# A change to a kernel

A Trainium2 kernel in raw Bass. Each change is traced through the code before it is run; then its result is given, and at the end why.

## The inputs

From the reference program:

~~~python
D_MODEL = 1024
BATCH = 1
SEQ = 256
DEPTH = 2
CONV_CH = D_MODEL // 2
CONV_WIDTH = 31
NSA_HEADS = 8
NSA_KV_HEADS = 2
HEAD_DIM = (D_MODEL // 2) // NSA_HEADS
CMP_BLOCK = 32
CMP_STRIDE = 16
CMP_HIDDEN = 256
SEL_BLOCK = 64
SEL_TOP_N = 16
WINDOW = 512
Q_BLOCK = 128
FORCE_SCORE = 1e4
SHORT_CONV_WIDTH = 3
MEM_LEN = 256
XA_HEADS = 4
XA_HEAD_DIM = D_MODEL // XA_HEADS
N_GROUPS = 4
EXPERTS_PER_GROUP = 8
N_EXPERTS = N_GROUPS * EXPERTS_PER_GROUP
EXPERT_HIDDEN = D_MODEL // 2
EXPERT_TOP_K = 2
DISPATCH_ROWS = 256
DN_ALPHA = (2 * DEPTH) ** 0.25
DN_BETA = (8 * DEPTH) ** -0.25
LN_EPS = 1e-5
NEG_INF = -1e30
KV_COLS = NSA_KV_HEADS * HEAD_DIM
EVEN_SPLIT_SIZES = (CONV_CH, CONV_CH, NSA_HEADS * HEAD_DIM, KV_COLS, KV_COLS, KV_COLS, KV_COLS, KV_COLS, KV_COLS, 3 * NSA_HEADS)
EVEN_IN_COLS = sum(EVEN_SPLIT_SIZES)
kernel_name = 'hybrid_conformer_nsa_shortconv_hmoe'
~~~

The reference program's inputs, by name, type and shape:

~~~text
x: float32 [1, 256, 1024]
mem: float32 [1, 256, 1024]
mem_wk: float32 [1024, 1024]
mem_wv: float32 [1024, 1024]
ev_w_in: float32 [1, 1024, 2328]
ev_conv_w: float32 [1, 31, 512]
ev_conv_b: float32 [1, 512]
ev_cnorm_g: float32 [1, 512]
ev_cnorm_b: float32 [1, 512]
ev_cmp_pe_k: float32 [1, 32, 64]
ev_cmp_w1_k: float32 [1, 2048, 256]
ev_cmp_w2_k: float32 [1, 256, 64]
ev_cmp_pe_v: float32 [1, 32, 64]
ev_cmp_w1_v: float32 [1, 2048, 256]
ev_cmp_w2_v: float32 [1, 256, 64]
ev_w_out: float32 [1, 1024, 1024]
od_w_in: float32 [1, 1024, 3072]
od_conv_w: float32 [1, 3, 1024]
od_w_out: float32 [1, 1024, 1024]
ln_mix_g: float32 [2, 1024]
ln_mix_b: float32 [2, 1024]
xa_wq: float32 [2, 1024, 1024]
xa_wo: float32 [2, 1024, 1024]
ln_xa_g: float32 [2, 1024]
ln_xa_b: float32 [2, 1024]
moe_wg: float32 [2, 1024, 4]
moe_bg: float32 [2, 4]
moe_we: float32 [2, 1024, 4, 8]
moe_be: float32 [2, 4, 8]
moe_w1: float32 [2, 32, 1024, 512]
moe_w3: float32 [2, 32, 1024, 512]
moe_w2: float32 [2, 32, 512, 1024]
ln_ffn_g: float32 [2, 1024]
ln_ffn_b: float32 [2, 1024]
~~~

## The kernel

This version passes the check below. Parts that the changes do not touch are left out, as marked.

~~~python
from contextlib import ExitStack
import concourse.bass as bass
from concourse import mybir
F32 = mybir.dt.float32
BF16 = mybir.dt.bfloat16
U32 = mybir.dt.uint32
I32 = mybir.dt.int32
ACT = mybir.ActivationFunctionType
ALU = mybir.AluOpType
AX = mybir.AxisListType.X
P = 128
D = 1024
S = 256
TT = S // P
KC = D // P
DEPTH = 2
# ... lines 17 to 21 left out
HD = (D // 2) // HEADS
CMP_STRIDE = 16
NCMP = (S - 32) // CMP_STRIDE + 1
XH = 4
# ... lines 26 to 35 stand in the diff
GELU_A = 0.044715
GELU_B = 0.7978845608028654
LN_COUNT = 3 * DEPTH
C_CB, C_CG, C_CN, C_OD, C_PK, C_PV, C_ALL = 0, 4, 8, 12, 36, 52, 68
class Steps:
    def __init__(self, eng, sem):
        self.eng, self.sem, self.n = eng, sem, 0
    def mark(self, ins):
        ins.then_inc(self.sem, 1)
        self.n += 1
        return self.n
    def wait(self, n=None):
        self.eng.wait_ge(self.sem, self.n if n is None else n)
    def do(self, ins):
        self.mark(ins)
        self.wait()
def program(nc, T, out):
    ctx = ExitStack()
    with ctx:
        def sb(name, shape, dt=F32):
            return ctx.enter_context(nc.sbuf_tensor(name, shape, dt))
        def sem(name):
            return ctx.enter_context(nc.semaphore(name))
        ring = sb("ring", [P, RING, 4096])
# ... lines 60 to 64 left out
        mem_kT = sb("mem_kT", [P, KC, S])
        mem_v = sb("mem_v", [P, TT, D])
        gb = sb("gb", [P, 2, D])
# ... lines 68 to 74 stand in the diff
        probT = sb("probT", [P, 2, 2, TT, S])
        z = prob[:, 0:1, :, :].rearrange("p o a (b s) -> p (o a) b s", b=2)
        ghid, gtmp = probT[0:64, 0, 0, 0, :], probT[0:64, 0, 0, 1, :]
# ... lines 78 to 86 left out
        ident = sb("ident", [P, P])
# ... lines 88 to 95 left out
        zero16 = sb("zero16", [P, 512], BF16)
        half = sb("half", [P, TT])
        iota = sb("iota", [P, CAP])
        eps = sb("eps", [P, 1])
        round_caps = sb("round_caps", [P, ROUNDS - 1])
# ... lines 101 to 112 left out
        ohg = sb("ohg", [P, TT, NG])
        esel = sb("esel", [P, TT, 8])
        etmp = sb("etmp", [P, TT, NG, EPG])
# ... lines 116 to 126 stand in the diff
            for names, sizes in shapes:
                n = 1
                for x_ in sizes:
                    n *= x_
                v_ = flat[:, at:at + n]
                at += n
                if len(sizes) > 1:
# ... lines 134 to 148 stand in the diff
        mv = sb("mv", [P, TT, 2])
        rstd = sb("rstd", [P, TT, 1])
        esum = sb("esum", [P, TT, NG])
        vare = sb("vare", [P, TT, 1])
        banks = [ctx.enter_context(nc.psum_tensor(f"bank{i}", [P, 512], F32)) for i in range(8)]
        loaded = [sem(f"loaded{i}") for i in range(RING)]
# ... lines 155 to 197 left out
        rounds_ready = sem("rounds_ready")
        held_over = sem("held_over")
        shift_done = [sem(f"shift_done{L}") for L in range(DEPTH)]
        class Family:
            def __init__(self, name):
                self.w1_used = sem(f"{name}_w1_used")
                self.hid_done = sem(f"{name}_hid_done")
# ... lines 205 to 211 stand in the diff
                self.y_done = sem(f"{name}_y_done")
                self.y_ready = sem(f"{name}_y_ready")
                self.scattered = sem(f"{name}_scattered")
                self.disp_built = sem(f"{name}_disp_built")
                self.disp_gated = sem(f"{name}_disp_gated")
                self.gather_done = sem(f"{name}_gather_done")
                self.gathered = sem(f"{name}_gathered")
        main = Family("first")
        over = [Family(f"more{L}") for L in range(DEPTH)]
        slot_of, slot_uses, slot_last = {}, [0] * RING, [None] * RING
        order = []
        bank_of, fills, rotation = {}, [0] * 8, [0]
        moe_base = []
        def slot(key):
            return ring[:, slot_of[key][0], :]
        def wait_loaded(eng, key):
            s, n = slot_of[key]
            eng.wait_ge(loaded[s], 16 * n)
        def claim(pe, key, bank=None):
            b = rotation[0] if bank is None else bank
            if bank is None:
                rotation[0] = (b + 1) % 8
            if fills[b]:
                pe.wait_ge(bank_drained[b], fills[b])
            fills[b] += 1
            bank_of[key] = (b, fills[b])
            return banks[b]
        def filled(ins, key):
            ins.then_inc(bank_filled[bank_of[key][0]], 1)
        def wait_filled(eng, key):
            b, n = bank_of[key]
            eng.wait_ge(bank_filled[b], n)
            return banks[b]
        def drained(ins, key):
            ins.then_inc(bank_drained[bank_of[key][0]], 1)
# ... lines 247 to 256 stand in the diff
        def _(sp):
            at = [0]
            def load(key, dst_view, src):
                s = at[0] % RING
                at[0] += 1
                last = slot_last[s]
                if last is not None:
                    sp.wait_ge(last[0], last[1])
# ... lines 265 to 268 left out
                sp.dma_start(dst_view(ring[:, s, :]), src).then_inc(loaded[s], 16)
# ... lines 270 to 275 left out
            sp.dma_start(x[:, :, :], T["x"][0].rearrange("(t p) d -> p t d", p=P)).then_inc(x_loaded, 16)
            load_cols("av", T["ev_w_in"][0], 0)
            load_cols("ag", T["ev_w_in"][0], 512)
            sp.dma_start(rows1[0:TAPS * CC, :], T["ev_conv_w"][0].rearrange("j (c p) -> (j c) p", p=P)).then_inc(rows_loaded, 16)
            for c, n in ((C_CB, "ev_conv_b"), (C_CG, "ev_cnorm_g"), (C_CN, "ev_cnorm_b")):
                sp.dma_start(rows2[c:c + CC, :], T[n][0].rearrange("(c p) -> c p", p=P)).then_inc(rows_loaded, 16)
            sp.dma_start(rows2[C_OD:C_OD + 24, :], T["od_conv_w"][0].rearrange("j (c p) -> (j c) p", p=P)).then_inc(rows_loaded, 16)
            for c, n in ((C_PK, "ev_cmp_pe_k"), (C_PV, "ev_cmp_pe_v")):
                sp.dma_start(rows2[c:c + 16, :], T[n][0].rearrange("(j l) d -> j (l d)", l=2)).then_inc(rows_loaded, 16)
            sp.dma_start(gb[:, :, :], T["mem"][0].rearrange("(t p) d -> p t d", p=P)).then_inc(mem_loaded, 16)
# ... lines 286 to 289 left out
            load_cols("mk1", T["mem_wk"], 512)
            for b, n in enumerate(("ev_cmp_w1_k", "ev_cmp_w1_v")):
                load(f"c{b}", lambda r: r.rearrange("p (j n) -> p j n", j=16),
                     T[n][0].rearrange("(j p) n -> p j n", p=P))
            load_cols("mv0", T["mem_wv"], 0)
# ... lines 295 to 301 stand in the diff
                    load_out("wo_mix0a", T["ev_w_out"][0], 0)
                    load_out("wo_mix0b", T["ev_w_out"][0], 512)
                else:
                    for h in range(2):
                        for part, c0 in (("c", D), ("h", 2 * D), ("b", 0)):
# ... lines 307 to 309 left out
                for h in range(2):
                    load_cols(f"xq{L}{h}", T["xa_wq"][L], 512 * h)
                for h in range(2):
                    load_out(f"xo{L}{'ab'[h]}", T["xa_wo"][L], 512 * h)
# ... lines 314 to 338 stand in the diff
                sp.dma_start(out[0, t * P:(t + 1) * P, :], x[:, t, :]).then_inc(stored, 16)
            sp.wait_ge(stored, 16 * TT)
        @block.tensor
        def _(pe):
            mm = nc.tensor.matmul
# ... lines 344 to 351 left out
            def transposed(key, src):
                for t in range(TT):
                    for h in range(2):
                        ps = claim(pe, (key, t, h))
                        if key[0] == "n" and h == 0:
                            if t == 1 or key[1] % 3 == 2:
                                keep_warm(ps, (20, 10)[t])
                            pe.wait_ge(n_ready, 2 * key[1] + t + 1)
# ... lines 360 to 577 left out
            for L in range(DEPTH):
# ... lines 579 to 652 left out
                for t in range(TT):
                    for h in range(2):
                        wait_drained(pe, (("n", 3 * L + 1), t, h))
                    for k in range(KC):
                        ins = mm(ps[:, t * 64:t * 64 + NG + NE], xT[:, k, t * P:(t + 1) * P], wr[:, L, k, :],
                                 start=(k == 0), stop=(k == KC - 1))
                filled(ins, ("lg", L))
                acc = []
                for t in range(TT):
                    for h in range(2):
                        acc.append(claim(pe, ("f", 3 * L + 2, t, h), bank=2 * t + h))
                for a in acc:
                    mm(a[:, :], zero16[:, 0:P], zero16[:, :], start=True, stop=False, skip_group_check=True)
                rotation[0] = 4
                ps = claim(pe, ("pos", L))
                keep_warm(ps, 15)
                pe.wait_ge(mask_ready, L + 1)
                mm(ps[:, 0:NE], tri[:, :], mask[:, 0, :], start=True, stop=True)
                mm(ps[:, NE:2 * NE], tri[:, :], mask[:, 1, :], start=True, stop=False)
                mm(ps[:, NE:2 * NE], ones[:, :], mask[:, 0, :], start=False, stop=True)
                mm(ps[:, 64:64 + NE], ones[:, :], mask[:, 0, :], start=True, stop=False)
                filled(mm(ps[:, 64:64 + NE], ones[:, :], mask[:, 1, :], start=False, stop=True), ("pos", L))
                pe.wait_ge(bank_drained[7], fills[7])
                keep_warm(banks[7], 6)
# ... lines 677 to 783 stand in the diff
                    transposed(("n", 3 * L + 2), x)
        def gain_bias(eng, ops, st, i, t):
            eng.wait_ge(gb_loaded, 32 * (i + 1))
            if i < LN_COUNT - 1:
                for h in range(2):
                    wait_filled(eng, (("n", i), t, h))
            else:
                eng.wait_ge(n_ready, 2 * i + t + 1)
            st.do(ops.tensor_tensor(x[:, t, :], x[:, t, :], gb[:, 0, :], ALU.mult))
            ops.tensor_tensor(x[:, t, :], x[:, t, :], gb[:, 1, :], ALU.add).then_inc(x_ready[t], 1)
        def norm_dve(st, v, i):
            if i == 0:
                v.wait_ge(small_loaded, 16 * 12)
            def stats(t):
                if i:
                    v.wait_ge(x_ready[t], i)
                for h in range(2):
                    key = ("f", i, t, h)
                    ps = wait_filled(v, key)
                    xx = x[:, t, h * 512:(h + 1) * 512]
                    drained(nc.vector.scalar_tensor_tensor(out=xx, in0=xx, scalar=ALPHA, in1=ps[:, :], op0=ALU.mult, op1=ALU.add), key)
                    wait_drained(v, key)
                    st.mark(nc.vector.bn_stats(out=bn[:, t, h, :], in_=xx))
                st.wait()
                nc.vector.bn_aggr(out=mv[:, t, :], in_=bn[:, t, :, :].rearrange("p a b -> p (a b)")).then_inc(ln_stats, 1)
            def plain(t):
                v.wait_ge(ln_rstd, 2 * i + t + 1)
                nc.vector.tensor_scalar(x[:, t, :], x[:, t, :], mv[:, t, 0:1], rstd[:, t, :], ALU.subtract, ALU.mult).then_inc(n_ready, 1)
            def to_xT(t):
# ... lines 813 to 818 left out
                drained(nc.vector.tensor_tensor(o, o, lngT[:, i, 1, 4:8].unsqueeze(2).to_broadcast([P, 4, P]), ALU.add), (("n", i), t, 1))
# ... lines 820 to 832 left out
        def norm_act(a, i):
            for t in range(TT):
                ps = wait_filled(a, (("n", i), t, 0))
                for k in range(4):
                    ins = nc.scalar.activation(xT[:, k, t * P:(t + 1) * P], ps[:, k * P:(k + 1) * P], ACT.Identity,
                                               scale=lngT[:, i, 0, k:k + 1], bias=lngT[:, i, 1, k:k + 1])
                drained(ins, (("n", i), t, 0))
        @block.vector
        def _(v):
            st = Steps(v, dve_step)
            tt, ts, stt, cp = nc.vector.tensor_tensor, nc.vector.tensor_scalar, nc.vector.scalar_tensor_tensor, nc.vector.tensor_copy
            nc.vector.memset(zero16[:, :], 0.0).then_inc(zero_ready, 1)
# ... lines 845 to 852 stand in the diff
                for h in range(2):
                    if h:
                        ps = wait_filled(v, (("x",), t, h))
                        drained(cp(xT[:, 4 * h:4 * h + 4, t * P:(t + 1) * P], ps[:, :].rearrange("p (k s) -> p k s", k=4)), (("x",), t, h))
            ps = wait_filled(v, ("cols",))
            ts(cw[:, 0:TAPS * CC], ps[:, 0:TAPS * CC], 0.5, None, ALU.mult)
            drained(cp(cols[:, :], ps[:, P:P + C_ALL]), ("cols",))
            wait_drained(v, ("cols",))
            for c in range(CC):
                v.wait_ge(sig_ready, c + 1)
                ps = banks[bank_of[("a", c)][0]]
                drained(stt(out=aT[:, c, PAD:PAD + S], in0=scr[:, c % 2, :], scalar=1.0, in1=ps[:, 0:S], op0=ALU.add, op1=ALU.mult), ("a", c))
            for t in range(TT):
                ps = wait_filled(v, (("mem",), t, 1))
                drained(cp(memT[:, 4:8, t * P:(t + 1) * P], ps[:, :].rearrange("p (k s) -> p k s", k=4)), (("mem",), t, 1))
# ... lines 868 to 877 left out
            for k in range(TAPS):
                for c in range(CC):
                    w = cw[:, k * CC + c:k * CC + c + 1]
                    src = aT[:, c, k:k + S]
# ... lines 882 to 989 left out
            for L in range(DEPTH):
# ... lines 991 to 1054 left out
                tt(rs[:, 2, :], top[:, :, 1, 1], top[:, :, 1, 0], ALU.subtract).then_inc(eexp_in, 1)
# ... lines 1056 to 1062 left out
                for t in range(TT):
                    ins = tt(mk[:, t, :, :], ohg[:, t, :].unsqueeze(2).to_broadcast([P, NG, EPG]),
                             esel[:, t, :].unsqueeze(1).to_broadcast([P, NG, EPG]), ALU.mult)
# ... lines 1066 to 1093 stand in the diff
                st.do(tt(rs[:, 4, :], rs[:, 4, :], rs[:, 1, :], ALU.mult))
                st.do(nc.vector.reciprocal(rs[:, 4, :], rs[:, 4, :]))
                st.do(tt(rs[:, 5, :], rs[:, 4, :], rs[:, 3, :], ALU.mult))
# ... lines 1097 to 1099 left out
                v.wait_ge(mask_ready, L + 1)
                st.do(tt(esel[:, :, :], e01[:, 0, :, :], e01[:, 1, :, :], ALU.add))
                for t in range(TT):
# ... lines 1103 to 1165 stand in the diff
            st = Steps(a, act_step)
            act, cp = nc.scalar.activation, nc.scalar.copy
            for t in range(TT):
                ps = wait_filled(a, (("x",), t, 0))
                drained(cp(xT[:, 0:4, t * P:(t + 1) * P], ps[:, :].rearrange("p (k s) -> p k s", k=4)), (("x",), t, 0))
            for c in range(CC):
# ... lines 1172 to 1174 left out
                act(scr[:, c % 2, :], ps[:, S:2 * S], ACT.Tanh, scale=0.5).then_inc(sig_ready, 1)
            for t in range(TT):
                ps = wait_filled(a, (("mem",), t, 0))
                drained(cp(memT[:, 0:4, t * P:(t + 1) * P], ps[:, :].rearrange("p (k s) -> p k s", k=4)), (("mem",), t, 0))
            a.wait_ge(consts_ready, 2)
            cp(causal16[:, :], causal[:, :])
            cp(ident16[:, :], ident[:, :]).then_inc(masks16_ready, 1)
            for j in range(2):
                ps = wait_filled(a, ("q", j))
                drained(nc.scalar.mul(qT[:, 2 * j:2 * j + 2, :], ps[:, :].rearrange("p (c s) -> p c s", c=2), HD ** -0.5), ("q", j))
# ... lines 1185 to 1252 left out
            for L in range(DEPTH):
# ... lines 1254 to 1265 left out
                def xexps(h):
# ... lines 1267 to 1272 left out
                    drained(act(prob[:, h % 2, 1, 0:S], ps[:, S:2 * S], ACT.Exp, bias=stat[:, o + 1:o + 2], accum_out=stat[:, o + 3:o + 4]), ("xs", L, h))
                def evac_xo(h):
                    ps = wait_filled(a, ("xo", L, h))
                    drained(cp(oT[:, 2 * h:2 * h + 2, :], ps[:, :].rearrange("p (c s) -> p c s", c=2)), ("xo", L, h))
# ... lines 1277 to 1285 left out
                for t in range(TT):
                    ins = act(esum[:, t, :], g8[:, t, 0:NG], ACT.Exp, bias=rs[:, 0, t:t + 1], accum_out=rs[:, 1, t:t + 1])
                    if t == 0:
                        st.mark(ins)
                ins.then_inc(gexp, 1)
# ... lines 1291 to 1321 stand in the diff
        def _(g):
            st = Steps(g, pool_step)
            ms, sel = nc.gpsimd.memset, nc.gpsimd.affine_select
            st.do(ms(ident[:, :], 0.0))
# ... lines 1326 to 1328 left out
            def small(dst, src):
                g.dma_start(dst, src).then_inc(small_loaded, 16)
# ... lines 1331 to 1335 left out
            for m in range(2):
                for s, n in enumerate(("ln_mix", "ln_xa", "ln_ffn")):
                    dst = lngT[:, :, m, :].rearrange("p (l s) k -> p s l k", s=3)[:, s, :, :]
                    g.dma_start(dst, T[f"{n}_{'gb'[m]}"].rearrange("l (p k) -> p l k", k=KC)).then_inc(small_loaded, 16)
            g.dma_start(rbias[:, :, 0:NG], T["moe_bg"].unsqueeze(0).to_broadcast([P, DEPTH, NG])).then_inc(bias_loaded, 16)
            g.dma_start(rbias[:, :, NG:NG + NE], T["moe_be"].rearrange("l g e -> l (g e)").unsqueeze(0).to_broadcast([P, DEPTH, NE])).then_inc(bias_loaded, 16)
# ... lines 1342 to 1393 left out
~~~

## The check

Each version is built for the chip and then run in the instruction-level simulator with its race detector on. The run must end, and the outputs must be finite and agree with the reference within bounds. A version can fail by a data race, a semaphore race, a deadlock, NaN or inf, wrong values, a read of memory that it has not written, or a refusal by the build. The simulator fills memory that was never written with NaN and refuses most reads of bytes that still belong to an earlier tile.

## Change 1, to the kernel above

~~~diff
--- before.py
+++ after.py
@@ -26,10 +26,12 @@
 NG = 4
 EPG = 8
 NE = NG * EPG
-CAP = 64
-PAIRS = NE // 2
+CAP = 32
+Q = 4
 ROUNDS = S // CAP
 RING = 6
+SETS = RING // 3
+TURNS = NE // SETS
 ALPHA = (2 * DEPTH) ** 0.25
 EPS = 1e-5
 NEG = -1e30
@@ -68,7 +70,7 @@
         qT = sb("qT", [P, CC, S])
         aT = sb("aT", [P, CC, PAD + S])
         kT = sb("kT", [P, 2, 2 * S])
-        xgT = kT[:, :, :].rearrange("p a b -> p (a b)").rearrange("p (k s) -> p k s", k=KC)
+        xgT = kT[:, :, :].rearrange("p a b -> p (a b)")[:, 0:KC * CAP].rearrange("p (k s) -> p k s", k=KC)
         blocks = sb("blocks", [P, 2, 16, 2, 16])
         v_sb = sb("v_sb", [P, TT, 2, P])
         prob = sb("prob", [P, 2, 2, 2 * S])
@@ -116,11 +118,11 @@
         e01 = sb("e01", [P, 2, TT, EPG])
         rs = sb("rs", [P, 8, TT])
         mask = sb("mask", [P, TT, NE])
-        place = sb("place", [P, TT, NE + 2])
-        gate = sb("gate", [P, TT, NE + 2])
-        counts = sb("counts", [P, 4, PAIRS])
-        rounds = sb("rounds", [P, PAIRS, 2], I32)
-        shifted = sb("shifted", [P, TT, 2])
+        place = sb("place", [P, TT, NE])
+        gate = sb("gate", [P, TT, NE])
+        counts = sb("counts", [P, 4, NE])
+        rounds = sb("rounds", [P, NE, 2], I32)
+        shifted = sb("shifted", [P, TT, 1])
         def carve(t, shapes):
             flat = t[:].rearrange({3: "p a b -> p (a b)", 4: "p a b c -> p (a b c)", 5: "p a b c d -> p (a b c d)"}[len(t.shape)])
             at, found = 0, []
@@ -134,15 +136,15 @@
                     v_ = v_.rearrange(f"p ({names}) -> p {names}", **dict(zip(names.split(), sizes)))
                 found.append(v_)
             return found
-        hid, hidT, th, u512 = carve(probT, [("n", (512,)), ("c s", (4, P)), ("n", (512,)), ("n", (512,))])
+        hid, hidT, th, glu = carve(probT, [("n", (P,)), ("c s", (4, CAP)), ("n", (P,)), ("n", (P,))])
         y, comb, disp, dispg = carve(prob, [
-            ("n", (D,)),
+            ("n", (D // Q,)),
             ("n", (S,)),
-            ("t e s", (TT, 2, CAP)),
-            ("t e s", (TT, 2, CAP))])
-        more_disp, more_dispg = carve(blocks, [("t e s", (TT, 2, CAP)), ("t e s", (TT, 2, CAP))])
-        (more_xgT,) = carve(qT, [("k s", (KC, P))])
-        (more_y,) = carve(aT, [("n", (D,))])
+            ("t s", (TT, CAP)),
+            ("t q s", (TT, Q, CAP))])
+        more_disp, more_dispg = carve(blocks, [("t s", (TT, CAP)), ("t q s", (TT, Q, CAP))])
+        (more_xgT,) = carve(qT, [("k s", (KC, CAP))])
+        (more_y,) = carve(aT, [("n", (D // Q,))])
         more_comb = scr[:, 0, :]
         u = sb("u", [P, S])
         bn = sb("bn", [P, TT, 2, 6])
@@ -205,7 +207,6 @@
                 self.tanh_done = sem(f"{name}_tanh_done")
                 self.glu_done = sem(f"{name}_glu_done")
                 self.hidden_ready = sem(f"{name}_hidden_ready")
-                self.hidT_done = sem(f"{name}_hidT_done")
                 self.hidT_ready = sem(f"{name}_hidT_ready")
                 self.comb_done = sem(f"{name}_comb_done")
                 self.comb_ready = sem(f"{name}_comb_ready")
@@ -247,10 +248,10 @@
         def wait_drained(eng, key):
             b, n = bank_of[key]
             eng.wait_ge(bank_drained[b], n)
-        def load_rounds(eng, pair):
-            at_ = rounds[0:1, bass.ds(pair, 1), :] if not isinstance(pair, int) else rounds[0:1, pair:pair + 1, :]
+        def load_rounds(eng, e):
+            at_ = rounds[0:1, bass.ds(e, 1), :] if not isinstance(e, int) else rounds[0:1, e:e + 1, :]
             n = eng.value_load(at_[:, 0, 0:1], min_val=0, max_val=ROUNDS - 1)
-            before = eng.value_load(at_[:, 0, 1:2], min_val=0, max_val=8)
+            before = eng.value_load(at_[:, 0, 1:2], min_val=0, max_val=TT * S // CAP)
             return n, before
         block = ctx.enter_context(nc.Block())
         @block.sync
@@ -295,7 +296,7 @@
             load_cols("mv1", T["mem_wv"], 512)
             PARTS = (("moe_w1", "w1_used"), ("moe_w3", "hid_done"), ("moe_w2", "y_done"))
             def expert_weights(name, L, i, j):
-                w = T[name][L].rearrange("(i j) a b -> i j a b", j=2)[i, j]
+                w = T[name][L].rearrange("(i j) a b -> i j a b", j=SETS)[i, j]
                 return w.rearrange("(p k) n -> p (k n)", p=P)
             for L in range(DEPTH):
                 if L == 0:
@@ -314,25 +315,27 @@
                 for s in range(RING):
                     if slot_last[s] is not None:
                         sp.wait_ge(slot_last[s][0], slot_last[s][1])
-                    sp.dma_start(ring[:, s, :], expert_weights(PARTS[s // 2][0], L, 0, s % 2)).then_inc(loaded[s], 16)
+                    sp.dma_start(ring[:, s, :], expert_weights(PARTS[s % 3][0], L, 0, s // 3)).then_inc(loaded[s], 16)
                 moe_base.append(list(slot_uses))
                 sp.wait_ge(rounds_ready, L + 1)
-                with sp.Fori(1, PAIRS) as i:
-                    n, before = load_rounds(sp, i - 1)
-                    for s in range(RING):
-                        if s % 2 == 0:
+                e0 = L * NE
+                with sp.Fori(1, TURNS) as i:
+                    for j in range(SETS):
+                        n, before = load_rounds(sp, i * SETS + (j - SETS))
+                        for m in range(3):
                             with sp.If(n > 0):
-                                sp.wait_ge((over[L].w1_used, over[L].hid_done, over[L].y_done)[s // 2], before + n)
+                                sp.wait_ge((over[L].w1_used, over[L].hid_done, over[L].y_done)[m], before + n)
                                 sp.sem_inc(held_over, 1)
-                            sp.wait_ge((main.w1_used, main.hid_done, main.y_done)[s // 2], i + L * PAIRS)
-                        sp.dma_start(ring[:, s, :], expert_weights(PARTS[s // 2][0], L, i, s % 2)).then_inc(loaded[s], 16)
-                n, before = load_rounds(sp, PAIRS - 1)
-                with sp.If(n > 0):
-                    sp.wait_ge(over[L].scattered, before + n)
-                    sp.sem_inc(held_over, 1)
+                            sp.wait_ge((main.w1_used, main.hid_done, main.y_done)[m], i * SETS + (e0 + j - SETS + 1))
+                            sp.dma_start(ring[:, 3 * j + m, :], expert_weights(PARTS[m][0], L, i, j)).then_inc(loaded[3 * j + m], 16)
+                for j in range(SETS):
+                    n, before = load_rounds(sp, NE - SETS + j)
+                    with sp.If(n > 0):
+                        sp.wait_ge(over[L].scattered, before + n)
+                        sp.sem_inc(held_over, 1)
                 for s in range(RING):
-                    slot_uses[s] += PAIRS
-                    slot_last[s] = ((main.w1_used, main.hid_done, main.y_done)[s // 2], (L + 1) * PAIRS)
+                    slot_uses[s] += TURNS
+                    slot_last[s] = ((main.w1_used, main.hid_done, main.y_done)[s % 3], e0 + NE - SETS + s // 3 + 1)
                 at[0] = 0
             for t in reversed(range(TT)):
                 sp.wait_ge(x_ready[t], LN_COUNT)
@@ -677,107 +680,94 @@
                 for b in range(4, 7):
                     pe.wait_ge(bank_drained[b], fills[b])
                 rotation[0] = 4
-                b1, b3 = banks[4:6]
-                bY = banks[6:8]
+                bX, b1, b3, bY = banks[4:8]
+                qs = [slice(q * CAP, (q + 1) * CAP) for q in range(Q)]
                 def gather(fam, d):
+                    for t in range(TT):
+                        for q in range(Q):
+                            w = D // Q
+                            ins = mm(bX[qs[q], 0:w], d[:, t, :], x[:, t, q * w:(q + 1) * w], start=(t == 0), stop=(t == TT - 1))
+                    ins.then_inc(fam.gather_done, 1)
+                def hidden(fam, m, slot_, xg):
+                    w = ring[:, slot_, :].rearrange("p (k n) -> p k n", k=KC)
                     for k in range(KC):
-                        for t in range(TT):
-                            src = x[:, t, :].rearrange("p (q k) -> p k q", k=KC)[:, k, :]
-                            ins = mm(bY[k // 4][:, (k % 4) * P:(k % 4 + 1) * P], src, d[:, t, :, :].rearrange("p e s -> p (e s)"),
-                                     start=(t == 0), stop=(t == TT - 1))
-                        if k % 4 == 3:
-                            ins.then_inc(fam.gather_done, 1)
-                def hidden(fam, m, xg):
-                    for k in range(KC):
-                        for j in range(2):
-                            w = ring[:, 2 * m + j, :].rearrange("p (k n) -> p k n", k=KC)
-                            ins = mm((b1, b3)[m][j * CAP:(j + 1) * CAP, :], xg[:, k, j * CAP:(j + 1) * CAP], w[:, k, :],
+                        for q in range(Q):
+                            ins = mm((b1, b3)[m][qs[q], 0:P], xg[:, k, :], w[:, k, q * P:(q + 1) * P],
                                      start=(k == 0), stop=(k == KC - 1))
                     ins.then_inc((fam.w1_used, fam.hid_done)[m], 1)
                 def turn(fam, dg):
+                    for t in range(TT):
+                        ins = nc.tensor.transpose(bY[:, S + t * P:S + (t + 1) * P], dg[:, t, :, :].rearrange("p q s -> p (q s)"), ident[:, :])
+                    ins.then_inc(fam.comb_done, 1)
+                def results(fam, slot_):
+                    w = ring[:, slot_, :].rearrange("p (c n) -> p c n", c=4)
+                    n = D // Q
                     for c in range(4):
-                        ins = nc.tensor.transpose(b1[:, c * P:(c + 1) * P], hid[:, :].rearrange("p (q c) -> p c q", c=4)[:, c, :], ident[:, :])
-                    ins.then_inc(fam.hidT_done, 1)
-                    for t in range(TT):
-                        ins = nc.tensor.transpose(b3[:, t * P:(t + 1) * P], dg[:, t, :, :].rearrange("p e s -> p (e s)"), ident[:, :])
-                    ins.then_inc(fam.comb_done, 1)
-                def results(fam):
-                    for c in range(4):
-                        for h in range(2):
-                            for j in range(2):
-                                w = ring[:, 4 + j, :].rearrange("p (c n) -> p c n", c=4)
-                                ins = mm(bY[h][j * CAP:(j + 1) * CAP, :], hidT[:, c, j * CAP:(j + 1) * CAP],
-                                         w[:, c, h * 512:(h + 1) * 512], start=(c == 0), stop=(c == 3))
+                        for q in range(Q):
+                            ins = mm(bY[qs[q], 0:n], hidT[:, c, :], w[:, c, q * n:(q + 1) * n], start=(c == 0), stop=(c == 3))
                     ins.then_inc(fam.y_done, 1)
                 def scatter(fam, cb, yy):
-                    for t in range(TT):
-                        for h in range(2):
-                            ins = mm(acc[2 * t + h][:, :], cb[:, t * P:(t + 1) * P], yy[:, h * 512:(h + 1) * 512],
-                                     start=False, stop=False, skip_group_check=True)
+                    for q, t in ((0, 0), (2, 0), (1, 1), (3, 1), (1, 0), (3, 0), (0, 1), (2, 1)):
+                        n = D // Q
+                        ins = mm(acc[2 * t + q // 2][:, (q % 2) * n:(q % 2 + 1) * n], cb[qs[q], t * P:(t + 1) * P], yy[qs[q], :],
+                                 start=False, stop=False, skip_group_check=True)
                     ins.then_inc(fam.scattered, 1)
-                p0 = L * PAIRS
-                g0 = L * (PAIRS + 1)
+                e0 = L * NE
                 for t in range(TT):
                     pe.wait_ge(x_ready[t], 3 * L + 2)
-                pe.wait_ge(main.disp_built, p0 + 1)
+                pe.wait_ge(main.disp_built, e0 + 1)
                 gather(main, disp)
-                def pair(i, last):
-                    n1 = i + (L * PAIRS + 1)
-                    pe.wait_ge(main.gathered, i * 2 + 2 * (p0 + 1))
-                    for m in range(2):
-                        for j in range(2):
-                            s = 2 * m + j
-                            pe.wait_ge(loaded[s], (i + (moe_base[L][s] + 1)) * 16)
-                        if m == 1:
-                            pe.wait_ge(main.comb_ready, i + (g0 + 1))
-                        hidden(main, m, xgT)
-                    pe.wait_ge(main.y_ready, i + (g0 + 1))
+                def expert(i, j, last):
+                    e = i * SETS + j
+                    n1 = i * SETS + (e0 + j + 1)
+                    ready = [(i + (moe_base[L][3 * j + m] + 1)) * 16 for m in range(3)]
+                    pe.wait_ge(main.gathered, n1)
+                    pe.wait_ge(loaded[3 * j], ready[0])
+                    hidden(main, 0, 3 * j, xgT)
+                    pe.wait_ge(loaded[3 * j + 1], ready[1])
+                    hidden(main, 1, 3 * j + 1, xgT)
+                    pe.wait_ge(main.disp_gated, n1)
+                    turn(main, dispg)
                     if not last:
-                        pe.wait_ge(main.disp_built, i + (p0 + 2))
+                        pe.wait_ge(main.disp_built, n1 + 1)
                         gather(main, disp)
-                    pe.wait_ge(main.hidden_ready, n1)
-                    pe.wait_ge(main.disp_gated, i + (p0 + 1))
-                    turn(main, dispg)
+                    pe.wait_ge(loaded[3 * j + 2], ready[2])
+                    pe.wait_ge(main.comb_ready, n1)
+                    pe.wait_ge(main.hidT_ready, n1)
+                    results(main, 3 * j + 2)
+                    pe.wait_ge(main.y_ready, n1)
                     scatter(main, comb, y)
-                    for s in (4, 5):
-                        pe.wait_ge(loaded[s], (i + (moe_base[L][s] + 1)) * 16)
-                    pe.wait_ge(main.hidT_ready, n1)
-                    if not last:
-                        pe.wait_ge(main.gathered, i * 2 + 2 * (p0 + 2))
-                    results(main)
                     pe.wait_ge(rounds_ready, L + 1)
-                    n, before = load_rounds(pe, i)
-                    with pe.Fori(0, ROUNDS - 1) as q:
-                        with pe.If(n > q):
-                            fam = over[L]
-                            k1 = before + q + 1
-                            pe.wait_ge(main.y_ready, i + (g0 + 2))
-                            pe.wait_ge(main.comb_ready, i + (g0 + 2))
-                            pe.wait_ge(fam.disp_built, k1)
-                            gather(fam, more_disp)
-                            pe.wait_ge(fam.gathered, k1 * 2)
-                            hidden(fam, 0, more_xgT)
-                            hidden(fam, 1, more_xgT)
-                            pe.wait_ge(fam.hidden_ready, k1)
-                            pe.wait_ge(fam.disp_gated, k1)
-                            turn(fam, more_dispg)
-                            pe.wait_ge(fam.hidT_ready, k1)
-                            results(fam)
-                            pe.wait_ge(fam.y_ready, k1)
-                            pe.wait_ge(fam.comb_ready, k1)
-                            scatter(fam, more_comb, more_y)
-                with pe.Fori(0, PAIRS - 1) as i:
-                    pair(i, False)
-                pair(PAIRS - 1, True)
-                pe.wait_ge(main.y_ready, g0 + PAIRS + 1)
-                pe.wait_ge(main.comb_ready, g0 + PAIRS + 1)
+                    n, before = load_rounds(pe, e)
+                    with pe.If(n > 0):
+                        with pe.Fori(0, ROUNDS - 1) as r:
+                            with pe.If(n > r):
+                                fam = over[L]
+                                k1 = before + r + 1
+                                if not last:
+                                    pe.wait_ge(main.gathered, n1 + 1)
+                                pe.wait_ge(fam.disp_built, k1)
+                                gather(fam, more_disp)
+                                pe.wait_ge(fam.gathered, k1)
+                                hidden(fam, 0, 3 * j, more_xgT)
+                                hidden(fam, 1, 3 * j + 1, more_xgT)
+                                pe.wait_ge(fam.disp_gated, k1)
+                                turn(fam, more_dispg)
+                                pe.wait_ge(fam.comb_ready, k1)
+                                pe.wait_ge(fam.hidT_ready, k1)
+                                results(fam, 3 * j + 2)
+                                pe.wait_ge(fam.y_ready, k1)
+                                scatter(fam, more_comb, more_y)
+                            pe.nop()
+                        pe.nop()
+                with pe.Fori(0, TURNS - 1) as i:
+                    for j in range(SETS):
+                        expert(i, j, False)
+                for j in range(SETS):
+                    expert(TURNS - 1, j, j == SETS - 1)
                 for t in range(TT):
                     for h in range(2):
                         a = acc[2 * t + h][:, :]
-                        ins = mm(a, comb[:, t * P:(t + 1) * P], y[:, h * 512:(h + 1) * 512], start=False, stop=False,
-                                 skip_group_check=True)
-                        if t == TT - 1 and h == 1:
-                            ins.then_inc(main.scattered, 1)
                         filled(mm(a, zero16[:, 0:P], zero16[:, :], start=False, stop=True, skip_group_check=True),
                                ("f", 3 * L + 2, t, h))
                 if L + 1 < DEPTH:
@@ -845,8 +835,6 @@
             nc.vector.memset(aT[:, :, 0:PAD], 0.0)
             nc.vector.memset(blocks[:, :, :, :, :], 0.0)
             nc.vector.memset(g8[:, :, :], NEG)
-            nc.vector.memset(place[:, :, NE:NE + 2], -1.0)
-            nc.vector.memset(gate[:, :, NE:NE + 2], 0.0)
             st.do(nc.vector.memset(pc[:, :, :, :], 0.0))
             zeros_set = st.n
             for t in range(TT):
@@ -1066,28 +1054,29 @@
                     if t == 0:
                         st.mark(ins)
                 ins.then_inc(mask_ready, 1)
-                def place_of(t_, pair):
-                    return t_[:, :, bass.ds(pair * 2, 2)] if not isinstance(pair, int) else t_[:, :, 2 * pair:2 * pair + 2]
+                def place_of(t_, e):
+                    return t_[:, :, bass.ds(e, 1)] if not isinstance(e, int) else t_[:, :, e:e + 1]
                 def build(fam, d, places):
-                    return tt(d, iota[:, :].unsqueeze(1).unsqueeze(1).to_broadcast([P, TT, 2, CAP]),
-                              places.unsqueeze(3).to_broadcast([P, TT, 2, CAP]), ALU.is_equal).then_inc(fam.disp_built, 1)
-                def weight(fam, d, dg, pair):
-                    tt(dg, d, place_of(gate, pair).unsqueeze(3).to_broadcast([P, TT, 2, CAP]), ALU.mult).then_inc(fam.disp_gated, 1)
-                def take(fam, xg, h):
-                    cp(xg[:, 4 * h:4 * h + 4, :], banks[6 + h][:, :].rearrange("p (k s) -> p k s", k=4)).then_inc(fam.gathered, 1)
+                    return tt(d, iota[:, :].unsqueeze(1).to_broadcast([P, TT, CAP]),
+                              places.to_broadcast([P, TT, CAP]), ALU.is_equal).then_inc(fam.disp_built, 1)
+                def weight(fam, d, dg, e):
+                    tt(dg, d.unsqueeze(2).to_broadcast([P, TT, Q, CAP]),
+                       place_of(gate, e).unsqueeze(3).to_broadcast([P, TT, Q, CAP]), ALU.mult).then_inc(fam.disp_gated, 1)
+                def take(fam, xg):
+                    nc.vector.transpose(xg, banks[4][:, 0:S].rearrange("p (q k) -> p k q", k=KC)).then_inc(fam.gathered, 1)
                 def silu_in(fam):
-                    stt(out=u512, in0=th, scalar=1.0, in1=banks[4][:, :], op0=ALU.add, op1=ALU.mult).then_inc(fam.glu_done, 1)
+                    stt(out=glu, in0=th, scalar=1.0, in1=banks[5][:, 0:P], op0=ALU.add, op1=ALU.mult).then_inc(fam.glu_done, 1)
                 def glu_out(fam):
-                    stt(out=hid, in0=u512, scalar=0.5, in1=banks[5][:, :], op0=ALU.mult, op1=ALU.mult).then_inc(fam.hidden_ready, 1)
-                nc.vector.memset(comb, 0.0).then_inc(main.comb_ready, 1)
-                nc.vector.memset(y, 0.0).then_inc(main.y_ready, 1)
+                    stt(out=hid, in0=glu, scalar=0.5, in1=banks[6][:, 0:P], op0=ALU.mult, op1=ALU.mult).then_inc(fam.hidden_ready, 1)
+                def turn(fam):
+                    nc.vector.transpose(hidT, hid.rearrange("p (q c) -> p c q", c=4)).then_inc(fam.hidT_ready, 1)
                 ps = wait_filled(v, ("pos", L))
                 pv = ps[:, 0:2 * NE].rearrange("p (t e) -> p t e", t=TT)
                 st.do(stt(out=place[:, :, 0:NE], in0=pv, scalar=1.0, in1=mask[:, :, :], op0=ALU.add, op1=ALU.mult))
                 st.do(ts(place[:, :, 0:NE], place[:, :, 0:NE], -1.0, None, ALU.add))
-                p0 = L * PAIRS
+                e0 = L * NE
                 build(main, disp, place_of(place, 0))
-                drained(nc.vector.tensor_reduce(counts[:, 0, :], ps[:, 64:64 + NE].rearrange("p (i j) -> p i j", j=2), AX, ALU.max), ("pos", L))
+                drained(cp(counts[:, 0, :], ps[:, 64:64 + NE]), ("pos", L))
                 v.wait_ge(gexp, L + 1)
                 v.wait_ge(eexp, L + 1)
                 st.do(ts(rs[:, 4, :], rs[:, 3, :], 1.0, None, ALU.add))
@@ -1103,63 +1092,71 @@
                     st.mark(tt(gate[:, t, 0:NE].rearrange("p (g e) -> p g e", g=NG), ohg[:, t, :].unsqueeze(2).to_broadcast([P, NG, EPG]),
                                esel[:, t, :].unsqueeze(1).to_broadcast([P, NG, EPG]), ALU.mult))
                 st.wait()
-                v.wait_ge(main.disp_built, p0 + 1)
+                v.wait_ge(main.disp_built, e0 + 1)
                 weight(main, disp, dispg, 0)
-                for h in range(2):
-                    v.wait_ge(main.gather_done, 2 * p0 + h + 1)
-                    take(main, xgT, h)
+                v.wait_ge(main.gather_done, e0 + 1)
+                take(main, xgT)
+                v.wait_ge(main.disp_gated, e0 + 1)
+                build(main, disp, place_of(place, 1))
                 wait_drained(v, ("pos", L))
                 st.do(ts(counts[:, 1, :], counts[:, 0, :], float(CAP), None, ALU.is_gt))
-                for r_ in (2, 3):
+                for r_ in range(2, ROUNDS):
                     st.do(stt(out=counts[:, 1, :], in0=counts[:, 0, :], scalar=float(r_ * CAP), in1=counts[:, 1, :], op0=ALU.is_gt, op1=ALU.add))
                 st.do(nc.vector.tensor_copy(rounds[:, :, 0], counts[:, 1, :]))
                 a_, b_ = 1, 2
-                for step in (1, 2, 4, 8):
+                for step in (1, 2, 4, 8, 16):
                     st.mark(cp(counts[:, b_, 0:step], counts[:, a_, 0:step]))
-                    st.do(tt(counts[:, b_, step:PAIRS], counts[:, a_, step:PAIRS], counts[:, a_, 0:PAIRS - step], ALU.add))
+                    st.do(tt(counts[:, b_, step:NE], counts[:, a_, step:NE], counts[:, a_, 0:NE - step], ALU.add))
                     a_, b_ = b_, (3 if a_ == 1 else a_)
                 st.mark(nc.vector.memset(rounds[:, 0, 1:2], 0))
-                cp(rounds[:, 1:PAIRS, 1], counts[:, a_, 0:PAIRS - 1]).then_inc(rounds_ready, 1)
+                cp(rounds[:, 1:NE, 1], counts[:, a_, 0:NE - 1]).then_inc(rounds_ready, 1)
                 v.wait_ge(rounds_ready, L + 1)
-                def pair(i, last):
-                    n1 = i + (L * PAIRS + 1)
-                    if not last:
-                        v.wait_ge(main.disp_gated, i + (p0 + 1))
-                        v.wait_ge(main.gather_done, i * 2 + 2 * (p0 + 1))
-                        build(main, disp, place_of(place, i + 1))
+                def expert(i, j, left):
+                    e = i * SETS + j
+                    n1 = i * SETS + (e0 + j + 1)
                     v.wait_ge(main.tanh_done, n1)
                     silu_in(main)
                     v.wait_ge(main.glu_done, n1)
+                    v.wait_ge(main.hid_done, n1)
                     glu_out(main)
-                    if not last:
-                        for h in range(2):
-                            v.wait_ge(main.gather_done, i * 2 + (2 * (p0 + 1) + h + 1))
-                            take(main, xgT, h)
+                    v.wait_ge(main.hidden_ready, n1)
+                    turn(main)
+                    if left > 0:
+                        v.wait_ge(main.gather_done, n1 + 1)
+                        take(main, xgT)
                         v.wait_ge(main.comb_done, n1)
-                        v.wait_ge(main.disp_built, i + (p0 + 2))
-                        weight(main, disp, dispg, i + 1)
-                    n, before = load_rounds(v, i)
-                    with v.Fori(0, ROUNDS - 1) as q:
-                        with v.If(n > q):
-                            fam = over[L]
-                            k1 = before + q + 1
-                            v.wait_ge(main.y_done, n1)
-                            ts(shifted[:, :, :], place_of(place, i), round_caps[:, bass.ds(q, 1)], None, ALU.subtract).then_inc(shift_done[L], 1)
-                            v.wait_ge(shift_done[L], k1)
-                            build(fam, more_disp, shifted[:, :, :])
-                            for h in range(2):
-                                v.wait_ge(fam.gather_done, k1 * 2 - 1 + h)
-                                take(fam, more_xgT, h)
-                            v.wait_ge(fam.disp_built, k1)
-                            weight(fam, more_disp, more_dispg, i)
-                            v.wait_ge(fam.disp_gated, k1)
-                            v.wait_ge(fam.tanh_done, k1)
-                            silu_in(fam)
-                            v.wait_ge(fam.glu_done, k1)
-                            glu_out(fam)
-                with v.Fori(0, PAIRS - 1) as i:
-                    pair(i, False)
-                pair(PAIRS - 1, True)
+                        v.wait_ge(main.disp_built, n1 + 1)
+                        weight(main, disp, dispg, e + 1)
+                    if left > 1:
+                        v.wait_ge(main.disp_gated, n1 + 1)
+                        build(main, disp, place_of(place, e + 2))
+                    n, before = load_rounds(v, e)
+                    with v.If(n > 0):
+                        with v.Fori(0, ROUNDS - 1) as r:
+                            with v.If(n > r):
+                                fam = over[L]
+                                k1 = before + r + 1
+                                ts(shifted[:, :, :], place_of(place, e), round_caps[:, bass.ds(r, 1)], None, ALU.subtract).then_inc(shift_done[L], 1)
+                                v.wait_ge(shift_done[L], k1)
+                                build(fam, more_disp, shifted[:, :, :])
+                                v.wait_ge(fam.disp_built, k1)
+                                weight(fam, more_disp, more_dispg, e)
+                                v.wait_ge(fam.gather_done, k1)
+                                take(fam, more_xgT)
+                                v.wait_ge(fam.tanh_done, k1)
+                                silu_in(fam)
+                                v.wait_ge(fam.glu_done, k1)
+                                v.wait_ge(fam.hid_done, k1)
+                                glu_out(fam)
+                                v.wait_ge(fam.hidden_ready, k1)
+                                turn(fam)
+                            v.nop()
+                        v.nop()
+                with v.Fori(0, TURNS - 1) as i:
+                    for j in range(SETS):
+                        expert(i, j, 2)
+                for j in range(SETS):
+                    expert(TURNS - 1, j, SETS - 1 - j)
                 norm_dve(st, v, 3 * L + 2)
         @block.scalar
         def _(a):
@@ -1291,31 +1288,29 @@
                 a.wait_ge(eexp_in, L + 1)
                 act(rs[:, 3, :], rs[:, 2, :], ACT.Exp).then_inc(eexp, 1)
                 def first_half(fam, n1):
-                    a.wait_ge(fam.hid_done, n1)
-                    act(th, banks[4][:, :], ACT.Tanh, scale=0.5).then_inc(fam.tanh_done, 1)
-                def second_half(fam, n1, cb, yy, last=None):
-                    a.wait_ge(fam.hidT_done, n1)
-                    cp(hidT[:, :, :], banks[4][:, :].rearrange("p (c s) -> p c s", c=4)).then_inc(fam.hidT_ready, 1)
+                    a.wait_ge(fam.w1_used, n1)
+                    act(th, banks[5][:, 0:P], ACT.Tanh, scale=0.5).then_inc(fam.tanh_done, 1)
+                def second_half(fam, n1, cb, yy):
                     a.wait_ge(fam.comb_done, n1)
-                    if last is not None:
-                        a.wait_ge(fam.scattered, last)
-                    cp(cb, banks[5][:, 0:S]).then_inc(fam.comb_ready, 1)
+                    cp(cb, banks[7][:, S:2 * S]).then_inc(fam.comb_ready, 1)
                     a.wait_ge(fam.y_done, n1)
-                    for h in range(2):
-                        ins = cp(yy[:, h * 512:(h + 1) * 512], banks[6 + h][:, :])
-                    ins.then_inc(fam.y_ready, 1)
-                g0 = L * (PAIRS + 1)
-                with a.Fori(0, PAIRS) as i:
-                    n1 = i + (L * PAIRS + 1)
-                    first_half(main, n1)
-                    second_half(main, n1, comb, y, i + (g0 + 1))
-                    a.wait_ge(rounds_ready, L + 1)
-                    n, before = load_rounds(a, i)
-                    with a.Fori(0, ROUNDS - 1) as q:
-                        with a.If(n > q):
-                            k1 = before + q + 1
-                            first_half(over[L], k1)
-                            second_half(over[L], k1, more_comb, more_y)
+                    cp(yy, banks[7][:, 0:D // Q]).then_inc(fam.y_ready, 1)
+                e0 = L * NE
+                with a.Fori(0, TURNS) as i:
+                    for j in range(SETS):
+                        n1 = i * SETS + (e0 + j + 1)
+                        first_half(main, n1)
+                        second_half(main, n1, comb, y)
+                        a.wait_ge(rounds_ready, L + 1)
+                        n, before = load_rounds(a, i * SETS + j)
+                        with a.If(n > 0):
+                            with a.Fori(0, ROUNDS - 1) as r:
+                                with a.If(n > r):
+                                    k1 = before + r + 1
+                                    first_half(over[L], k1)
+                                    second_half(over[L], k1, more_comb, more_y)
+                                a.nop()
+                            a.nop()
                 if L + 1 < DEPTH:
                     norm_act(a, 3 * L + 2)
         @block.gpsimd
~~~

### Trace

1. Hunks in order.
- Constants: `CAP` 32, `Q` 4, `ROUNDS` 8, `SETS` 2, `TURNS` 16.
- `xgT`, `hid`, `hidT`, `th`, `glu`, `y`, `comb`, `disp`, `dispg`, `more_disp`, `more_dispg`, `more_xgT` and `more_y` are recarved. `place` and `gate` lose two columns. `counts` and `rounds` are per expert.
- `hidT_done` is removed, and the bound of `before` is 16.
- SP: slot `3*j+m` holds part m of expert `2i+j`.
- PE: `bX, b1, b3, bY` are banks 4 to 7. `gather` and `results` write by quadrant, `turn` goes into `bY[:, S:]`, `scatter` uses row tiles, and the trailing scatter is gone.
- DVE: `take` and `turn` become `nc.vector.transpose`, the seed memsets are removed, and `build` runs two experts ahead.
- ACT: tanh reads bank 5, and both copies read bank 7.

2. Shapes and space. The `probT` carve is 512 of 2048 elements, `prob` is 256+256+64+256 = 832 of 2048, and `blocks` is 320 of 1024. `counts` and `rounds` grow by a few hundred bytes. `round_caps` follows `ROUNDS - 1`, and its fill is among the lines left out. With 512 assignments at 32 a round, `before` stays at or under 16, which matches the new bound. The prefix steps 1, 2, 4, 8, 16 move (a,b) through (1,2), (2,3), (3,2), (2,3), (3,2), ending with a=2. No step writes its own source.

3. Layout. `gather` puts x[slot, q*256+n] at partition 32q+slot, column n. `take` views the column as `(q k)` with k=8, so block k holds columns q'*8+k. The 32×32 block transpose gives partition 32q+q', free (k, slot), and feature q*256+q'*8+k = 8p+k. The weights use `(p k) n`, so row 8p+k agrees. For `hid`, the hidden index is q*128+q'*4+c = 4p+c, which agrees with `w` at c=4. `scatter` contracts over 32 slots in quadrant q, with `comb` replicated over q by `dispg`. The arithmetic is consistent.

4. Accumulation groups. In `gather`, `hidden` and `results`, four groups interleave in one bank, each on its own quadrant. The Trainium skill, "PSUM — Partial Sum Buffer", states that `start` clears bits per bank × written quadrant, so these groups are independent. `turn` overwrites `bY[:, 256:512]` before `results` opens, so no open group loses its bits.

5. SP ring. For i=1, j=0 the waits are `e0+1` on `w1_used`, `hid_done` and `y_done`, which is expert 0's use of slots 0 to 2. For i=15, j=1 the value is `e0+30`, expert 29, the previous user of slots 3 to 5. `slot_last` is `e0+31` and `e0+32`, the last two experts. PE's `ready` is `(i+base+1)*16`. These counts match.

6. Removed seeds. `comb_ready` and `y_ready` now count one per expert, and PE waits `n1` for both before `scatter`. ACT writes `comb` and `y` for expert e before that read, so the memsets are not needed. `place_of(place, e+2)` peaks at 31 (i=14, j=1), and `left > 1` is false in the last turn, so no index passes `NE`.

7. Bank 4. Does `gather(e+1)` overwrite it under `take(e)`? PE waits `main.gathered, n1` at the top of `expert`, which closes it. Does `take(e+1)` overwrite `xgT` under `hidden(e)`? DVE has waited `hid_done, n1` and then `gather_done, n1+1`, which also closes it.

8. Banks 5 and 6. `hidden(e+1)` rewrites both. `results(e)` waited `hidT_ready, n1`, which comes after `glu_out(e)` through `hidden_ready`, and after tanh through `tanh_done` and `glu_done`. ACT and DVE read bank 5 in turn, ordered by `tanh_done`. The order is complete.

9. Bank 7. `turn(e)` precedes the `comb` copy (`comb_done`), which precedes `results(e)` (`comb_ready`), which precedes the `y` copy (`y_done`), which precedes `scatter(e)` (`y_ready`). `turn(e+1)` follows that last wait on PE. No two engines meet in the bank.

10. Removed `a.wait_ge(fam.scattered, last)`. Can ACT rewrite `comb` for e+1 while `scatter(e)` reads it? The copy waits `comb_done, n1+1`, raised by `turn(e+1)`, issued after `scatter(e)`. The Trainium skill, "TensorE: Matmul & The Clock Gate", states that matmuls complete in program order. The same holds for `y` through `y_done`, so the dropped wait is covered.

11. `disp` and `dispg`. `build(e+2)` follows `gather_done, n1+1` and `disp_gated, n1+1`, the two readers of `disp(e+1)`. `weight(e+1)` follows `comb_done, n1`. In the preamble, `build(1)` follows `gather_done, e0+1` and `disp_gated, e0+1`. For DVE `turn(e+1)` against `results(e)` reading `hidT`, `hid_done, n1+1` lies behind it on PE. These all close.

12. Overflow rounds, likely at a mean load of 16 against `CAP` 32. The wait `v.wait_ge(main.y_done, n1)` is dropped. The first buffers written are `shifted` and `more_disp`. The previous round's `build` was waited through `disp_built`, and its gather through `gather_done`. Does `weight` rewrite `more_dispg` under the previous round's PE `turn`? For r≥1, DVE has waited `fam.hid_done, k1-1` and its own steps. PE raises `hid_done` before it issues `turn(fam, more_dispg)` for round k1-1, and DVE never waits `fam.comb_done`. So `weight(k1)` is not ordered after that read, a race reached only when one expert needs n≥2, more than 64 tokens. Across experts, main's `hid_done` of the later expert covers it. The shared `th`, `glu`, `hid` and `hidT` are covered by `fam.hid_done` and `fam.hidT_ready`, since PE runs the round after `scatter(main)`.

13. `scatter` row tiles. Each matmul has `cb[qs[q]]` and `yy[qs[q]]` starting at partition 32q, so it is row tile q with a 128-partition output. The banks `2t + q//2` in order are: q0→0, q2→1, q1→2, q3→3, q1→0, q3→1, q0→2, q2→3. Bank 0 is written by row tile 0 and then by row tile 1, bank 1 by tiles 2 and 3, bank 2 by tiles 1 and 0, and bank 3 by tiles 3 and 2. No semaphore stands between any of the eight; only the last carries `then_inc`. The Trainium skill, "PSUM — Partial Sum Buffer", states that different row tiles may not access one bank at once, that software must synchronise them, and that disjoint columns still collide. The ordering spaces each pair four matmuls apart, but row-tiled matmuls run concurrently, and spacing is not a wait. The old `scatter` used full 128-row operands and had no such pair.

14. Weighing. The layout, counts and most waits close, and no deadlock appears. The unsynchronised row-tile pair of step 13 occurs on the first expert of layer 0 for any routing, so it ranks first. The `more_dispg` race of step 12 depends on the data and comes later. The operand legality of the strided `nc.vector.transpose` from PSUM is a smaller build risk, on which the Trainium skill does not say more than the 32×32 block rule. The forecast is a PSUM bank conflict in `scatter`, reported as a data race.

Verdict before the run: it fails with a data race (chance of passing: 33 in 100).

### Result

The version failed with a data race.

~~~text
PsumBankConflict: PSUM bank conflict (core 0): PE WRITE(bank0) and the earlier PE WRITE(bank0) both use PSUM bank 0, partitions 0-31, and nothing orders them: the earlier instruction is PE instruction #899 and engine PE is only synchronized with PE instructions through #898. PSUM collision: two Tensor Engine matmuls from different row tiles (stationary operands at SBUF partitions 0 and 32, tiling mode 32x128) write the same PSUM bank quadrant (partitions 0-127 and 0-127) without ordering. The PE array runs different row tiles of one tiling mode concurrently; on trn2 this is NRT error 1004 (PSUM_COLLISION) at 4 or more fp32 columns per matmul and silently wrong sums at 1-2 columns.
Prior Instruction I-1723 :  PE Matmult wait:S[first_y_ready]>=R[PE_tmp_1616] out=[dt.float32@bank0_set:[[512, 128], [1, 256]]] in=[dt.float32@prob_set:[[2048, 32], [1, 256]], dt.float32@prob_set+256:[[2048, 32], [1, 128]]] start_tensor_calc=False stop_tensor_calc=False tile_size=(32, 128) tile_position=(0, 0) 
Current Instruction I-1727 :  PE Matmult out=[dt.float32@bank0_set+256:[[512, 128], [1, 256]]] in=[dt.float32@prob_set+65536:[[2048, 32], [1, 256]], dt.float32@prob_set+65792:[[2048, 32], [1, 128]]] start_tensor_calc=False stop_tensor_calc=False tile_size=(32, 128) tile_position=(32, 0) 
~~~

## Trying a fix

Step 13 found it: instructions I-1723 and I-1727 are `scatter`'s first and fifth matmuls, at SBUF partitions 0 and 32, both writing bank 0. A wait after the fourth separates every such pair. Step 12's `more_dispg` race is mended too, by placing `weight` after `gather_done`.

~~~diff
--- before.py
+++ after.py
@@ -209,4 +209,5 @@
                 self.hidden_ready = sem(f"{name}_hidden_ready")
                 self.hidT_ready = sem(f"{name}_hidT_ready")
+                self.half_scattered = sem(f"{name}_half_scattered")
                 self.comb_done = sem(f"{name}_comb_done")
                 self.comb_ready = sem(f"{name}_comb_ready")
@@ -707,7 +708,10 @@
                             ins = mm(bY[qs[q], 0:n], hidT[:, c, :], w[:, c, q * n:(q + 1) * n], start=(c == 0), stop=(c == 3))
                     ins.then_inc(fam.y_done, 1)
-                def scatter(fam, cb, yy):
-                    for q, t in ((0, 0), (2, 0), (1, 1), (3, 1), (1, 0), (3, 0), (0, 1), (2, 1)):
+                def scatter(fam, cb, yy, count):
+                    for s, (q, t) in enumerate(((0, 0), (2, 0), (1, 1), (3, 1), (1, 0), (3, 0), (0, 1), (2, 1))):
                         n = D // Q
+                        if s == 4:
+                            ins.then_inc(fam.half_scattered, 1)
+                            pe.wait_ge(fam.half_scattered, count)
                         ins = mm(acc[2 * t + q // 2][:, (q % 2) * n:(q % 2 + 1) * n], cb[qs[q], t * P:(t + 1) * P], yy[qs[q], :],
                                  start=False, stop=False, skip_group_check=True)
@@ -737,5 +741,5 @@
                     results(main, 3 * j + 2)
                     pe.wait_ge(main.y_ready, n1)
-                    scatter(main, comb, y)
+                    scatter(main, comb, y, n1)
                     pe.wait_ge(rounds_ready, L + 1)
                     n, before = load_rounds(pe, e)
@@ -758,5 +762,5 @@
                                 results(fam, 3 * j + 2)
                                 pe.wait_ge(fam.y_ready, k1)
-                                scatter(fam, more_comb, more_y)
+                                scatter(fam, more_comb, more_y, k1)
                             pe.nop()
                         pe.nop()
@@ -1140,8 +1144,8 @@
                                 v.wait_ge(shift_done[L], k1)
                                 build(fam, more_disp, shifted[:, :, :])
+                                v.wait_ge(fam.gather_done, k1)
+                                take(fam, more_xgT)
                                 v.wait_ge(fam.disp_built, k1)
                                 weight(fam, more_disp, more_dispg, e)
-                                v.wait_ge(fam.gather_done, k1)
-                                take(fam, more_xgT)
                                 v.wait_ge(fam.tanh_done, k1)
                                 silu_in(fam)
~~~

The first four matmuls use four banks, as do the last four, and the wait now parts the halves. The next `scatter` follows `y_ready`, which lies behind all eight. Three semaphores replace the three `hidT_done` ones, and `n1` and `k1` rise by one per call. The closing zero matmuls still follow row tiles without a wait, but in another tiling mode. Faults later in the run, hidden so far, are the main risk. Chance of passing: 76 in 100.

The patched version passed the check.

The pass shows that the wait on `half_scattered` satisfies the race detector with values in bounds; the patched version was not run on a chip. It cures the fault: each bank's second row tile starts only after its first has completed. Overlap between the halves is given up, and the fifth matmul waits for four where one shares its bank. The moved `weight` was not tested alone, and no printed line shows that the run takes a second overflow round for one expert.

## Why change 1 failed

The rule, stated by the message and by the Trainium skill's PSUM page: different row tiles of one tiling mode run concurrently, so two that write one bank quadrant need explicit ordering or separate banks. The kernel before the change used full 128-row operands in `scatter`, so no row tiles met.

On a chip an overlap at 256 columns raises error 1004. Whether the spacing of four matmuls prevents the overlap was not run.

The trace in hindsight. Step 13 decided it: its bank list names the colliding pair and the missing wait. Step 2 left the fill of `round_caps` to unprinted lines, and "Overflow rounds, likely" in step 12 was a guess about routing. The build doubt of step 14 is settled: the strided `nc.vector.transpose` from PSUM was built, and the patched version keeps it; its values were checked in the simulator only. Step 14 was wrong that only the 32×32 block rule bears on that operand: the PSUM page also lets VectorE read PSUM in any dtype at a multiple of its element size. The race of step 12 follows from the code, but no run shows it.

To carry over. When a change slices matmul operands at 32-partition offsets, list the output bank of each row tile; two row tiles of one tiling mode writing one bank quadrant need explicit ordering (such as a wait or an explicit drain) or separate banks, and disjoint columns or issue spacing do not count as ordering.
